# A change to a kernel

A Trainium2 kernel in raw Bass. Each change is traced through the code before it is run; then its result is given, and at the end why.

## The inputs

From the reference program:

~~~python
D_MODEL = 1024
BATCH = 1
SEQ = 128
DEPTH = 2
DEC_BATCH = 1
DEC_SEQ = 256
PAST_LEN = 128
GRID_W = 64
N_EVEN = (DEPTH + 1) // 2
N_ODD = DEPTH // 2
NORM_EPS = 1e-6
ROPE_BASE = 10000.0
HA = 4
DKA = 128
DVA = 128
GLA_CHUNK = 16
HB = 4
DKB = 128
DVB = 128
MLSTM_CHUNK = 64
HQ_C = 8
HKV_C = 2
G_C = HQ_C // HKV_C
HD_C = 64
WINDOW = 128
BAND_BLOCK = 128
H_D = 8
D_CQ = 384
D_C = 256
NOPE = 64
ROPE = 32
VD = 64
Q_BLOCK = 128
D_FF = -(-8 * D_MODEL // (3 * 256)) * 256
MIX_EVEN = HA * DVA + HB * DVB
MIX_ODD = HQ_C * HD_C + H_D * VD
EVEN_SPLITS = (HA * DKA, HA * DKA, HA * DKA, HA * DVA, HA * DVA, HB * DKB, HB * DKB, HB * DVB, HB * DVB, 4 * HB)
ODD_SPLITS = (HQ_C * HD_C, HKV_C * HD_C, HKV_C * HD_C, D_CQ, D_C, ROPE)
P_EVEN = sum(EVEN_SPLITS)
P_ODD = sum(ODD_SPLITS)
F32 = jnp.float32
kernel_name = 'hybrid_diffusion_prefix_trunk_step'
~~~

The reference program's inputs, by name, type and shape:

~~~text
x_prompt: float32 [1, 128, 1024]
x_sample: float32 [1, 256, 1024]
state_hgrn: float32 [1, 1, 2, 4, 128, 128]
state_mlstm_c: float32 [1, 1, 2, 4, 128, 128]
state_mlstm_n: float32 [1, 1, 2, 4, 128]
state_mlstm_m: float32 [1, 1, 2, 4]
cache_swa_k: float32 [1, 1, 128, 2, 64]
cache_swa_v: float32 [1, 1, 128, 2, 64]
cache_mla_ckv: float32 [1, 1, 128, 256]
cache_mla_krope: float32 [1, 1, 128, 32]
c: float32 [1, 1024]
c_ctx: float32 [1024]
w_in_even: float32 [1, 1024, 4624]
hgrn_lower_bounds: float32 [2, 2, 512]
hgrn_norm_g: float32 [1, 128]
mlstm_gate_bias: float32 [1, 4, 4]
mlstm_norm_g: float32 [1, 128]
w_out_even: float32 [1, 1024, 1024]
w_in_odd: float32 [1, 1024, 1440]
swa_sink: float32 [1, 8]
mla_q_norm_g: float32 [1, 384]
mla_w_uq: float32 [1, 384, 768]
mla_kv_norm_g: float32 [1, 256]
mla_w_uk: float32 [1, 256, 512]
mla_w_uv: float32 [1, 256, 512]
w_out_odd: float32 [1, 1024, 1024]
ada_w: float32 [2, 1024, 6144]
ada_b: float32 [2, 6144]
norm1_g: float32 [2, 1024]
norm2_g: float32 [2, 1024]
ffn_w1: float32 [2, 1024, 2816]
ffn_w3: float32 [2, 1024, 2816]
ffn_w2: float32 [2, 2816, 1024]
final_norm_g: float32 [1024]
~~~

## The kernel

This version passes the check below. Parts that the changes do not touch are left out, as marked.

~~~python
from contextlib import ExitStack
import numpy as np
import concourse.bass as bass
from concourse import mybir
F32 = mybir.dt.float32
F32R = mybir.dt.float32r
BF16 = mybir.dt.bfloat16
I32 = mybir.dt.int32
ALU = mybir.AluOpType
ACT = mybir.ActivationFunctionType
AX = mybir.AxisListType
P = 128
# ... lines 13 to 15 left out
TL = 256
T = TC + TL
# ... lines 18 to 25 left out
TK = T + P
BIG = 1e30
TURN_LAG, VALUE_LAG = 2, 3
PR = 3
# ... lines 30 to 41 left out
for _name, _k in (("ident", 128), ("ones", 128), ("levels", 8 * 128),
# ... lines 43 to 45 left out
NCONST = _n
# ... lines 47 to 50 left out
NALL = _n
def shape_constants():
    out = np.zeros((P, NALL), np.float32)
# ... lines 54 to 56 left out
    put("ident", np.eye(P, dtype=np.float32))
    put("ones", np.ones((P, P), np.float32))
    pos = np.arange(TL)
    rows, cols = (pos // 64).astype(np.float32), (pos % 64).astype(np.float32)
    for name, d, n in (("swa", 64, 2), ("mla", 32, 4)):
        ax, half = d // 2, d // 4
        inv = (10000.0 ** (-np.arange(0, ax, 2, dtype=np.float32) / ax)).astype(np.float32)
        cos, sin = np.zeros((d, TL), np.float32), np.zeros((d, TL), np.float32)
        turn = np.zeros((d, d), np.float32)
        for a, at in ((0, rows), (1, cols)):
# ... lines 67 to 92 left out
VADA, VADA_UP = ADA_PLACES["ffn0"], 12
VADA_AT_UP = {3 + 3 * n // 2: n for n in range(VADA_UP)}
VADA_AT_DOWN = {n: VADA_UP + n for n in range(VADA - VADA_UP)}
def ada_units(place):
    at = 0
    for name, n in ADA_PLACES.items():
        if name == place:
# ... lines 100 to 105 stand in the diff
    add = lambda name, n, kt, cols, first=0: units.extend((name, first + i, kt, cols) for i in range(n))
    def ada(place, first=0, end=None):
        units.extend((f"ada{n // 24}", n % 24, 2, 1024) for n in ada_units(place)[first:end])
    ada("start", 0, 6)
    add("in0", 1, DT, 256)
    ada("start", 6)
    add("in0", 5, DT, 256, 1)
# ... lines 113 to 151 left out
def build(nc, I, O):
    units = plan_units()
    RAW, SPLIT = 3, 2
    number = {(n, i): u for u, (n, i, _, _) in enumerate(units)}
    native = [n.startswith("ada") for n, _, _, _ in units]
    split_units = [u for u in range(len(units)) if not native[u]]
    split_index = {u: s for s, u in enumerate(split_units)}
    native_index = {u: s for s, u in enumerate(u for u in range(len(units)) if native[u])}
    ctx = ExitStack()
    with ctx:
        def sb(name, shape, dt=F32):
            return ctx.enter_context(nc.sbuf_tensor(name, shape, dt))
        def sem(name):
            return ctx.enter_context(nc.semaphore(name))
        X = sb("X", [P, DT, T])
        h_hi = sb("h_hi", [P, DT, T], F32R)
        h_lo = sb("h_lo", [P, DT, T], F32R)
        raw = [sb(f"raw{i}", [P, 2048]) for i in range(RAW)]
        w_hi = [sb(f"w_hi{i}", [P, 2048], F32R) for i in range(SPLIT)]
        w_lo = [sb(f"w_lo{i}", [P, 2048], F32R) for i in range(SPLIT)]
        const = sb("const", [P, NCONST])
        vec = sb("vec", [P, NROWS])
        ada_b_col = sb("ada_b_col", [P, 96])
        cond = sb("cond", [P, DT, 32])
        ada_row = sb("ada_row", [P, 2, 256])
        mod = sb("mod", [P, 2, 48, 2])
        gain = sb("gain", [P, 4, DT, 2])
        lb = sb("lb", [P, 8])
        oml = sb("oml", [P, 8])
        bound_exp = sb("bound_exp", [P, 3, 8])
        row_in = sb("row_in", [1, 32])
        rowb = sb("rowb", [P, 32])
        m0_col = sb("m0_col", [4, 2])
        sq = sb("sq", [P, 2, T])
# ... lines 186 to 192 stand in the diff
                return [phase.enter_context(nc.sbuf_tensor(n, s, dt)) for n, s, dt in tensors]
        xtok, vec_rows, ada_rows = overlay([
            ("xtok", [P, NCH, D], F32), ("vec_rows", [P, P], F32), ("ada_rows", [96, P], F32)])
        HB = [P, H, T]
        (q, PFSI, kf, kb, SF, PX, Qd, Kd, Am, S0, C0, va, vb, ga, E67, qm, km, tot, cols) = overlay(
            [("q", HB, F32), ("PFSI", [P, 2, H, T], F32)] + [(n, HB, F32) for n in ("kf", "kb", "SF", "PX", "Qd", "Kd")]
            + [("Am", [P, NCH, H, P], F32), ("S0", [P, 2, H, P], F32), ("C0", [P, 2, H, P + 1], F32),
               ("va", [P, NCH, 512], F32), ("vb", [P, NCH, H, P + 1], F32), ("ga", [P, NCH, 512], F32),
               ("E67", [P, 2, 512], F32), ("qm", HB, F32), ("km", HB, F32), ("tot", [P, 2, H], F32),
# ... lines 202 to 217 stand in the diff
        y_all = vada_raw[:].rearrange("p a b -> p (a b)")
        y_tok = y_all[:, 0:NCH * D].rearrange("p (c e) -> p c e", c=NCH)
        y_g = y_all[:, NCH * D:NCH * D + D]
        y_rstd = sq[:, 0, 0:NCH]
        def cst(name):
            a, k = CONSTS[name]
            return const[:, a:a + k] if a < NCONST else const_odd[:, a - NCONST:a - NCONST + k]
        ident, ones = cst("ident"), cst("ones")
# ... lines 226 to 256 left out
        two_banks = [ctx.enter_context(nc.psum_tensor(f"banks{i}", [P, 1024], F32)) for i in range(4)]
        bank = [two_banks[i // 2][:, i % 2 * 512:i % 2 * 512 + 512] for i in range(8)]
        class Ring:
# ... lines 260 to 263 left out
            def fill(self, pe, key):
                m = self.at[key] = len(self.at)
                if m >= self.n:
                    pe.wait_ge(self.free[m % self.n], m // self.n)
                return self.places[self.banks[m % self.n]]
# ... lines 269 to 279 left out
        score = Ring("score", [0, 1], two_banks)
# ... lines 281 to 283 left out
        S = {}
# ... lines 285 to 299 left out
        signal("roped", "cq_sq", "cq_rstd", "cq_t", "cqhi", "cq_ready", "ckv_ready", "cache_ready", "odd_sent",
               "neg_max", "p_ready", "pv_hi", "masks_ready")
# ... lines 302 to 304 left out
        pieces = {u: (2 if n.startswith("up") else 6 if n == "uq" else 3 if n == "out1" else 4 if n == "in1" and i < 2 else 1)
                  for u, (n, i, _, _) in enumerate(units)}
# ... lines 307 to 315 left out
        def mix_part(h, tile):
            kind, part, j = tile
            base = 0 if kind == "swa" else 4
# ... lines 319 to 324 left out
            mm.then_inc(S["half_used"], 1)
        jobs = []
        for kind in ("swa", "mla"):
            jobs += [(kind, "ctx", (2 * g, 2 * g + 1), 0, 0, P) for g in range(2)]
            jobs += [(kind, "lat", (j,), t, P, T) for j in range(4) for t in (1, 2)]
        job_tile = [(kind, part, pairs[0] // 2 if part == "ctx" else pairs[0]) for kind, part, pairs, _, _, _ in jobs]
        ends = [(n == 0 or job_tile[n - 1] != job_tile[n], n == len(jobs) - 1 or job_tile[n + 1] != job_tile[n])
# ... lines 332 to 339 stand in the diff
        ring_place = {s: n % SPLIT for n, s in enumerate(ring_units)}
        former = {s: ring_units[n - SPLIT] for n, s in enumerate(ring_units) if n >= SPLIT}
        def high(s):
            return w_hi[ring_place[s]] if s in ring_place else x_hi
        def low_part(s):
            return w_lo[ring_place[s]] if s in ring_place else x_lo
        lo_need = [0]
# ... lines 347 to 349 left out
        def _(pe):
# ... lines 351 to 353 left out
            def three(out, terms, first=True, last=True):
                for j, (s_hi, s_lo, m_hi, m_lo) in enumerate(terms):
# ... lines 356 to 367 left out
            def features(key, u, c, k_tiles=DT, x=(h_hi, h_lo), n=T):
                out = dense.fill(pe, key)[:, 0:n]
# ... lines 370 to 374 left out
            def first_features(keys, u, ready, first=0, end=DT):
                if first == 0:
                    first_outs[:] = [dense.fill(pe, key)[:, 0:T] for key in keys]
                for k in range(first, end):
                    unit_ready(u, k)
                    pe.wait_ge(S["h_ready"], ready + k + 1)
                    for i, out in enumerate(first_outs):
# ... lines 382 to 386 left out
            def tokens(key, u, c, n, chunk, k_tiles=DT, x=(h_hi, h_lo), out=None, more=False, last=True):
                bk = dense.fill(pe, key) if out is None else out[0]
# ... lines 389 to 394 left out
                for j, (s_hi, s_lo, m_hi, m_lo) in enumerate(terms):
# ... lines 396 to 404 left out
            def half_rows(j):
                u, i = number[("in0", j)], j % 2
                for c in range(NCH):
                    if i == 0:
                        halves_out[c] = dense.fill(pe, ("in0v", j // 2, c))
# ... lines 410 to 423 left out
            def turn(ring, key, parts):
                bk = ring.fill(pe, key)
                for at, src in parts:
                    rows, cols = src.shape
                    tr = pe.transpose(bk[0:cols, at:at + rows], src, const[0:rows, 0:rows])
                tr.then_inc(ring.done, 1)
            def strips(out, i, w):
                for k in range(2):
                    for g in range(4):
                        mm = pe.matmul(out[32 * g:32 * g + 32, 0:256], cond[:, 2 * i + k, :], w[:, k, 256 * g:256 * g + 256],
                                       start=i == 0 and k == 0, stop=i == 3 and k == 1, skip_group_check=True)
                return mm
            ada_out = [None]
            def ada_bank(n):
                if n % 4 == 0:
                    ada_out[0] = adas.fill(pe, ("ada", n // 4))
# ... lines 440 to 449 left out
            def columns_to(end):
                while columns_made[0] < end:
# ... lines 452 to 454 left out
                    for j in range(2):
                        tr = pe.transpose(out[:, j * P:j * P + P], ada_row[:, p % 2, j * P:j * P + P], ident)
                    tr.then_inc(adas.done, 1)
# ... lines 458 to 548 left out
            def level(i):
                pe.wait_ge(S["level_ready"], i + 1)
                for c in range(NCH):
                    out = misc.fill(pe, ("level", i, c))
                    k_side, q_side = (km, q) if i == 0 else (Kd, Qd)
                    for h in range(H):
                        mm = pe.matmul(out[:, h * P:(h + 1) * P], k_side[:, h, c * P:(c + 1) * P],
                                       q_side[:, h, c * P:(c + 1) * P], start=h == 0, stop=h == H - 1,
                                       skip_group_check=True)
                    mm.then_inc(misc.done, 1)
            def gate_step(j):
# ... lines 560 to 570 left out
                elif j == 9:
# ... lines 572 to 574 left out
                    for d, tri, order in ((0, tri_f, (0, 1, 2)), (1, tri_b, (0, 2, 1))):
                        for i, c in enumerate(order):
                            o = out[:, (c * 2 + d) * 4:(c * 2 + d) * 4 + 4]
                            if i == 2:
                                pe.matmul(o, ones, LF[:, order[1], d, :], start=False, stop=False,
                                          skip_group_check=True)
                            mm = pe.matmul(o, tri, LF[:, c, d, :], start=d == 0 and c == 0, stop=True,
                                           skip_group_check=True)
# ... lines 583 to 591 left out
            def hgrn_end(j):
# ... lines 593 to 596 left out
                elif j == 15:
                    for i, c in enumerate((0, 0, 1, 2)):
                        misc.was_read(pe, ("kfin", i))
                        out = misc.fill(pe, ("kv", i))
                        for h in range(H):
                            mm = pe.matmul(out[:, h * P:(h + 1) * P], kt4[i][:, h * P:(h + 1) * P],
                                           va[:, c, h * P:(h + 1) * P], start=h == 0, stop=h == H - 1,
                                           skip_group_check=True)
# ... lines 605 to 696 left out
            out = mix.fill(pe, "n_out")
            mix.was_read(pe, ("X", 2 * H))
            pe.transpose(out[0:8, 0:P], C_new[:, :, P], ident).then_inc(mix.done, 1)
# ... lines 700 to 710 left out
            first_features([("qc", 0), ("qc", 1)], in1(0), 24)
            for j in range(2, 4):
                features(("qc", j), in1(1), j % 2 * P)
# ... lines 714 to 719 left out
            def rotate(key, matrix, src):
                out = misc.fill(pe, key)
                pe.matmul(out[:, 0:TL], matrix, src, start=True, stop=True).then_inc(misc.done, 1)
# ... lines 723 to 727 left out
            def norm_of(key, k_tiles, n0):
                out = misc.fill(pe, key)
# ... lines 730 to 737 left out
            for j in range(4):
                dense.was_read(pe, ("qc", j))
                rotate(("rot", j), turn_s, qc[:, j, P:T])
            dense.was_read(pe, ("kc",))
            rotate(("rot", 4), turn_s, kT[:, P:T])
            dense.was_read(pe, ("kr",))
            out = misc.fill(pe, ("rep",))
            pe.matmul(out[:, 0:T], cst("rep")[96:128, :], krr[96:128, :], start=True, stop=True).then_inc(misc.done, 1)
            misc.was_read(pe, ("rep",))
            rotate(("rot", 5), turn_m, kr4[:, P:T])
            pe.wait_ge(S["cache_in"], 16 * 7)
            turn(misc, ("cache",), [(0, cin_k[:]), (P, cin_r[:].rearrange("p a b -> p (a b)")),
                                    (2 * P, cin_c[:, 0:P]), (3 * P, cin_c[:, P:2 * P])])
            modulation("cq")
            pe.wait_ge(S["cq_ready"], 3)
            for i in range(2):
                u = number[("uq", i)]
                for j in range(2):
                    features(("qn", 2 * i + j), u, j * P, 3, (cq_hi, cq_lo))
                features(("qr", i), u, 2 * P, 3, (cq_hi, cq_lo))
            for i in range(2):
                dense.was_read(pe, ("qr", i))
                rotate(("rot", 6 + i), turn_m, qr[:, i, P:T])
            pe.wait_ge(S["ckv_ready"], 2)
            misc.was_read(pe, ("cache",))
            for j in range(4):
                features(("kn", j), number[("uk", j // 2)], j % 2 * P, 2, (ckv_hi, ckv_lo), n=TK)
            for c in range(4):
                for i in range(2):
                    if i == 0:
                        bk = tokens(("vm", c), number[("uv", 0)], 0, 256, c, 2, (ckv_hi, ckv_lo), last=False)
                    else:
                        tokens(("vm", c), number[("uv", 1)], 0, 256, c, 2, (ckv_hi, ckv_lo), out=(bk, 256))
            release[number[("uv", 0)]] = release[number[("uv", 1)]]
            pe.wait_ge(S["cq_t"], 5)
            turn(misc, ("ctx_cache",), [(0, kT[:, 0:P]), (P, ckvf[:, 0, 0:P]), (2 * P, ckvf[:, 1, 0:P]),
                                        (3 * P, kr4[0:32, 0:P])])
            def scores(n, job):
                kind, part, pairs, t, k0, nk = job
                if n == 0:
                    pe.wait_ge(S["roped"], 8)
                    adas.was_read(pe, ("ada", 11))
                    dense.was_read(pe, ("vm", 3))
# ... lines 781 to 794 stand in the diff
                            mm = pe.matmul(both[:, at:at + P], ident_r[:, :], band_r[:, t - 1, :],
                                           start=False, stop=True, skip_group_check=True)
                else:
                    for i, j in enumerate(pairs):
                        for x in range(2):
                            pe.matmul(both[:, 512 * x + i * nk:512 * x + i * nk + nk],
                                      qn[64 * x:64 * x + 64, j, tq], kn[64 * x:64 * x + 64, j, k0:k0 + nk],
                                      start=i == 0, stop=False, skip_group_check=True)
                    for i, j in enumerate(pairs):
# ... lines 804 to 807 left out
                        for x in range(2):
                            h = 2 * j + x
                            r = h % 4 * 32
                            mm = pe.matmul(both[:, 512 * x + i * nk:512 * x + i * nk + nk],
                                           qr[r:r + 32, h // 4, tq], kr4[r:r + 32, k0:k0 + nk],
                                           start=False, stop=True, skip_group_check=True, tile_position=(r, 0))
                mm.then_inc(score.done, 1)
            def turned(n, job):
# ... lines 816 to 826 stand in the diff
                turned_in.was_read(pe, ("pT", n))
                first, last = ends[n]
                if first:
                    pv_bank[0] = pvs.fill(pe, ("pv", job_tile[n]))
                for i, j in enumerate(pairs):
                    at = i * P if part == "ctx" else (t - 1) * P
                    for k in range(nk // P):
                        chunk = k0 // P + k
                        for x in range(2):
                            v = (vt[:, chunk, 64 * x:64 * x + 64] if kind == "swa"
                                 else vm[:, chunk, (2 * j + x) * 64:(2 * j + x) * 64 + 64])
                            mm = pe.matmul(pv_bank[0][64 * x:64 * x + 64, at:at + P], v,
                                           pT[:, n % 2, 384 * x + i * nk + k * P:384 * x + i * nk + (k + 1) * P],
                                           start=k == 0 and at == 0, stop=k == nk // P - 1, skip_group_check=True)
# ... lines 841 to 846 left out
            for n in range(len(jobs) + VALUE_LAG):
                if n < len(jobs):
                    scores(n, jobs[n])
                if 0 <= n - TURN_LAG < len(jobs):
                    turned(n - TURN_LAG, jobs[n - TURN_LAG])
                if n >= VALUE_LAG:
                    values(n - VALUE_LAG, jobs[n - VALUE_LAG])
# ... lines 854 to 860 left out
            out = misc.fill(pe, "y_stat")
            pe.wait_ge(S["sq_ready"], 10)
            for c in range(NCH):
                for i in range(2):
                    mm = pe.matmul(out[:, c:c + 1], sq[:, i, c * P:(c + 1) * P], ones[:, 0:1],
                                   start=c == 0 and i == 0, stop=i == 1, skip_group_check=True)
            mm.then_inc(misc.done, 1)
        @block.sync
        def _(sp):
# ... lines 870 to 875 left out
            for u, (name, i, kt, cols) in enumerate(units):
# ... lines 877 to 898 left out
                elif name == "in1" and i < 2:
                    src = k_first(w["in1"])[:, :, 0:512].rearrange("p k (g j e) -> p k g j e", g=2, j=4)
                    to = dst.rearrange("p k (j g e) -> p k g j e", j=2, g=2)
                    pieces_of = [(to[:, :, g, j], src[:, :, g, 2 * i + j]) for g in range(2) for j in range(2)]
                elif name == "out1":
                    cols = slice(i * 256, i * 256 + 256)
                    swa = w["out1"][0:512, cols].rearrange("(x j e) n -> e x j n", x=2, j=4)
                    pieces_of = [(dst[64 * x:64 * x + 64, 0:4, :], swa[:, x]) for x in range(2)]
# ... lines 907 to 919 left out
                for to, src in pieces_of:
                    if name == "uq" or (name == "in1" and i < 2):
                        with nc.allow_non_contiguous_dma(reason="short runs of heads"):
                            sp.dma_start(to, src).then_inc(raw_in[u % RAW], 16)
                    else:
                        sp.dma_start(to, src).then_inc(raw_in[u % RAW], 16)
        @block.gpsimd
        def _(pool):
# ... lines 928 to 936 left out
            for s, u in enumerate(split_units):
# ... lines 938 to 941 left out
                for at in range(0, n, 512):
                    to = min(at + 512, n)
                    ins = pool.tensor_tensor(low_part(s)[:, at:to], raw[u % RAW][:, at:to],
# ... lines 945 to 947 left out
        def _(act):
            own = [0]
            split_at = [0]
            def step(ins):
                own[0] += 1
                ins.then_inc(S["act_own"], 1)
                act.wait_ge(S["act_own"], own[0])
# ... lines 955 to 975 left out
            def norm(n, base):
# ... lines 977 to 980 left out
                act.activation(rstd[:, 0, :], rstd[:, 0, :], ACT.Exp, scale=-0.5).then_inc(S["rstd_ready"], 1)
# ... lines 982 to 1058 left out
            act.activation(bound_exp[:, 0:2, :], bound_exp[:, 0:2, :], ACT.Exp).then_inc(S["bounds_exp"], 1)
            act.dma_start(const[:, 2 * P:NCONST], I["shape_constants"][:, 2 * P:NCONST]).then_inc(S["rest_in"], 16)
# ... lines 1061 to 1134 left out
            def values_in(j):
                act.wait_ge(S["weights_exp"], j + 1)
                at = 2 * P - 1 if j % 2 == 0 else 0
                act.activation(k_in[:, j % 2, :], k_tok[:, j // 2 * P:(j // 2 + 1) * P], ACT.Copy,
                               scale=weight_in[j][:, at:at + 1]).then_inc(S["k_in_ready"], 1)
# ... lines 1140 to 1143 left out
            def states(j):
                bk = mix.filled(act, ("X", j))
                if j < 2 * H:
# ... lines 1147 to 1149 left out
                    for c in (1, 2):
                        e = act.activation(state_part[:, j % 2, c, :], bk[:, (c - 1) * (P + 1):c * (P + 1)], ACT.Copy,
                                           scale=ss[:, c, d, h:h + 1])
# ... lines 1153 to 1158 left out
            def roots(ap, ready, done, n):
                act.wait_ge(S[ready], n)
                step(act.activation(ap, ap, ACT.Ln, bias=eps_col[:, :], scale=1.0 / P))
                act.activation(ap, ap, ACT.Exp, scale=-0.5).then_inc(S[done], 1)
            def head_high(i):
                bk = mix.filled(act, ("head", i))
                g = vec[:, ROWS["hgrn_norm_g" if i < H else "mlstm_norm_g"][0]:][:, 0:1]
                act.activation(h_hi[:, i, :], bk[:, 0:T], ACT.Copy, scale=g).then_inc(S["hhi_ready"], 1)
            act.wait_ge(S["m_cols"], 2)
            act.activation(em, em, ACT.Exp, scale=-1.0)
            act.activation(ss, ss, ACT.Exp).then_inc(S["m_cols_exp"], 1)
# ... lines 1170 to 1208 left out
            cache = [(cin_k[:], I["cache_swa_k"].rearrange("b n t h e -> (b n t) (h e)")),
                     (vt[:, 3, :], I["cache_swa_v"].rearrange("b n t h e -> (b n t) (h e)")),
                     (cin_c[:], I["cache_mla_ckv"].rearrange("b n t e -> (b n t) e"))]
            cache += [(cin_r[:, i, :], I["cache_mla_krope"].rearrange("b n t e -> (b n t) e")) for i in range(4)]
            adas.filled(act, ("ada", first_vada + VADA // 4 - 1))
            act.dma_start(const_odd[:, :], I["shape_constants"][:, NCONST:NALL]).then_inc(S["odd_in"], 16)
# ... lines 1215 to 1217 left out
            act.activation(ident_r[:, :], ident, ACT.Copy)
            act.wait_ge(S["odd_in"], 16)
            for t in range(2):
                m = act.activation(band_r[:, t, :], cst(f"band{t}"), ACT.Copy)
            m.then_inc(S["masks_ready"], 1)
            end = end_of("uv", 2)
            for j in range(4):
                ahead("in1", j // 2, end)
                evacuate(dense, ("qc", j), qc[:, j, :], lambda b: b[:, 0:T])
            ahead("in1", 2, end)
            evacuate(dense, ("kc",), kT[:, 0:T], lambda b: b[:, 0:T])
            evacuate(dense, ("vc",), vt[:, 0:3, :], lambda b: b[:, 0:T].rearrange("p (c e) -> p c e", c=3))
            for j in range(3):
                ahead("in1", 3 + j // 2, end)
                evacuate(dense, ("cq", j), cqf[:, j, :], lambda b: b[:, 0:T])
            evacuate(dense, ("ckv", 0), ckvf[:, 0, :], lambda b: b[:, 0:T])
            ahead("in1", 5, end)
            evacuate(dense, ("ckv", 1), ckvf[:, 1, :], lambda b: b[:, 0:T])
            evacuate(dense, ("kr",), krr[96:128, :], lambda b: b[96:128, 0:T])
            low_rank = (("cq_norm", cqf, 3), ("ckv_norm", ckvf, 2))
            for i, (key, src, k_tiles) in enumerate(low_rank):
# ... lines 1239 to 1245 left out
            for i, (key, src, k_tiles) in enumerate(low_rank):
                bk = misc.filled(act, key)
                act.activation(rstd[:, i, :], bk[:, 0:T], ACT.Ln, bias=eps_col[:, :], scale=1.0 / (k_tiles * P))\
                    .then_inc(misc.read(key), 1)
            for i, (key, src, k_tiles) in enumerate(low_rank):
                misc.was_read(act, key)
                act.activation(rstd[:, i, :], rstd[:, i, :], ACT.Exp, scale=-0.5).then_inc(S["cq_rstd"], 1)
            evacuate(misc, ("rep",), kr4[:, 0:T], lambda b: b[:, 0:T])
            for k in range(5):
                act.wait_ge(S["cq_t"], k + 1)
                dst, src = (cq_hi[:, k, :], cqf[:, k, :]) if k < 3 else (ckv_hi[:, k - 3, 0:T], ckvf[:, k - 3, :])
                act.activation(dst, src, ACT.Copy).then_inc(S["cqhi"], 1)
            bk = misc.filled(act, ("cache",))
            act.activation(kT[:, T:TK], bk[:, 0:P], ACT.Copy)
            act.activation(kr4[:, T:TK], bk[:, P:2 * P], ACT.Copy)
            act.activation(ckv_hi[:, :, T:TK], bk[:, 2 * P:512].rearrange("p (k t) -> p k t", k=2), ACT.Copy)\
                .then_inc(S["cache_ready"], 1)
            for i in range(2):
                ahead("uq", i, end)
                for j in range(2):
                    evacuate(dense, ("qn", 2 * i + j), qn[:, 2 * i + j, :], lambda b: b[:, 0:T])
                evacuate(dense, ("qr", i), qr[:, i, :], lambda b: b[:, 0:T])
            for j in range(4):
                ahead("uk", j // 2, end)
                evacuate(dense, ("kn", j), kn[:, j, :], lambda b: b[:, :])
            split_to(end)
            for c in range(4):
                evacuate(dense, ("vm", c), vm[:, c, :], lambda b: b[:, :])
            bk = misc.filled(act, ("ctx_cache",))
            act.activation(out_k[:], bk[:, 0:P], ACT.Copy)
            act.activation(out_c[:], bk[:, P:3 * P], ACT.Copy)
            act.activation(out_r[:], bk[:, 3 * P:3 * P + 32], ACT.Copy).then_inc(misc.read(("ctx_cache",)), 1)
            misc.was_read(act, ("ctx_cache",))
            act.dma_start(O[6].rearrange("b n t h e -> (b n t) (h e)"), out_k[:]).then_inc(S["odd_sent"], 16)
            act.dma_start(O[7].rearrange("b n t h e -> (b n t) (h e)"), vt[:, 0, :]).then_inc(S["odd_sent"], 16)
            act.dma_start(O[8].rearrange("b n t e -> (b n t) e"), out_c[:]).then_inc(S["odd_sent"], 16)
            act.dma_start(O[9].rearrange("b n t e -> (b n t) e"), out_r[:]).then_inc(S["odd_sent"], 16)
            for n in range(len(jobs) + VALUE_LAG):
# ... lines 1284 to 1286 left out
                if 0 <= m < len(jobs):
                    w = len(jobs[m][2]) * jobs[m][5]
                    if m >= 2:
                        if ("pv", m - 2) in marks:
                            act.wait_ge(S["half_used"], marks[("pv", m - 2)])
                        else:
                            pvs.filled(act, ("pv", job_tile[m - 2]))
                    both = turned_in.filled(act, ("pT", m))
                    act.activation(sides(pT[:, m % 2, :], w), sides(both[:, :], w), ACT.Copy)\
                        .then_inc(turned_in.read(("pT", m)), 1)
# ... lines 1297 to 1303 stand in the diff
                    both = score.filled(act, ("s", n))
# ... lines 1305 to 1315 stand in the diff
                    bk = pvs.filled(act, ("pv", job_tile[m]))
                    act.activation(mix_part(h_hi, job_tile[m]), mix_bank(bk, job_tile[m]), ACT.Copy)\
                        .then_inc(S["pv_hi"], 1)
            act.wait_ge(S["odd_sent"], 64)
            out_projection(1, 3)
            norm(3, 32)
            split_to(split_index[number[("up1", 2)]] + 1)
# ... lines 1323 to 1325 left out
            step(act.activation(y_rstd, bk[:, 0:NCH], ACT.Ln, bias=eps_col[:, :], scale=1.0 / D))
            act.activation(y_rstd, y_rstd, ACT.Exp, scale=-0.5).then_inc(S["y_rstd_ready"], 1)
# ... lines 1328 to 1330 left out
            step(act.activation(y_tok[:, 0, :], y_tok[:, 0, :], ACT.Copy, scale=y_rstd[:, 0:1]))
# ... lines 1332 to 1337 left out
        def _(dve):
# ... lines 1339 to 1341 left out
            def step(ins):
                own[0] += 1
                ins.then_inc(S["dve_own"], 1)
                dve.wait_ge(S["dve_own"], own[0])
# ... lines 1346 to 1368 left out
            def gains(n):
                l, k = n // 2, 1 + 3 * (n % 2)
                step(dve.tensor_scalar(gain[:, n], mod[:, l, 8 * k:8 * k + 8, :], 1.0, None, ALU.add))
                g = vec[:, ROWS[f"norm{n % 2 + 1}_g"][0] + 8 * l:][:, 0:8]
                step(dve.tensor_tensor(gain[:, n], gain[:, n], g.unsqueeze(2).to_broadcast([P, 8, 2]), ALU.mult))
            def norm(n, base, place):
                l, k = n // 2, 3 * (n % 2)
                def low(m):
                    dve.wait_ge(S["hhi_ready"], base + m + 1)
                    for c, a, b in ((1, 0, TC), (0, TC, T)):
                        ins = dve.scalar_tensor_tensor(h_lo[:, m, a:b], ht[:, m % 2, a:b], mod[:, l, 8 * k + m, c:c + 1],
# ... lines 1380 to 1382 left out
                for m in range(DT):
                    if m >= 2:
                        dve.wait_ge(S["h_ready"], base + m - 1)
                    for c, a, b in ((1, 0, TC), (0, TC, T)):
                        ins = dve.scalar_tensor_tensor(ht[:, m % 2, a:b], X[:, m, a:b], gain[:, n, m, c:c + 1],
                                                       rstd[:, 0, a:b], ALU.mult, ALU.mult)
# ... lines 1389 to 1394 left out
            def add_squares(n, m):
                if m == 0:
                    step(dve.tensor_tensor(sq[:, 0, :], X[:, 0, :], X[:, 0, :], ALU.mult))
                elif m < DT - 1:
                    step(dve.tensor_tensor(sq[:, 1, :], X[:, m, :], X[:, m, :], ALU.mult))
                    ins = dve.tensor_tensor(sq[:, 0, :], sq[:, 0, :], sq[:, 1, :], ALU.add)
                    if m < DT - 2:
                        step(ins)
# ... lines 1403 to 1405 left out
                else:
                    dve.tensor_tensor(sq[:, 1, :], X[:, m, :], X[:, m, :], ALU.mult).then_inc(S["sq_ready"], 1)
            def take_y(m):
# ... lines 1409 to 1412 left out
                dve.tensor_tensor(y_tok[:, :, f], bk[:, 0:T].rearrange("p (c e) -> p c e", c=NCH),
                                  y_g[:, f].unsqueeze(1).to_broadcast([P, NCH, P]), ALU.mult)\
                    .then_inc(misc.read(("y", m)), 1)
            def residual(key, n, l, m, k):
                bk = dense.filled(dve, key)
                for c, a, b in ((1, 0, TC), (0, TC, T)):
                    ins = dve.scalar_tensor_tensor(X[:, m, a:b], bk[:, a:b], mod[:, l, 8 * k + m, c:c + 1],
                                                   X[:, m, a:b], ALU.mult, ALU.add)
# ... lines 1421 to 1423 left out
            def ffn(l):
# ... lines 1425 to 1428 left out
                for f in range(FT):
# ... lines 1430 to 1433 left out
                    dve.tensor_tensor(uf[:, f % 2, :], sa[:, f % 2, :], bk[:, 0:T], ALU.mult)\
# ... lines 1435 to 1461 left out
                    bk = dense.filled(dve, ("x", c, g))
                    dve.tensor_copy(X[:, 4 * g:4 * g + 4, c * P:(c + 1) * P],
                                    bk[:, :].rearrange("p (j t) -> p j t", j=4)).then_inc(dense.read(("x", c, g)), 1)
            bk = misc.filled(dve, "vec")
            dve.tensor_copy(vec[:, :], bk[:, 0:NROWS]).then_inc(misc.read("vec"), 1)
            bk = misc.filled(dve, "ada_b")
            dve.tensor_copy(ada_b_col[:, :], bk[:, 0:96]).then_inc(misc.read("ada_b"), 1)
# ... lines 1469 to 1475 stand in the diff
                add_squares(0, m)
            modulation("start", 4)
            biases_to(2)
            gains(0)
            norm(0, 0, None)
            b0, b1 = col("hgrn_lower_bounds")[:, 0:8], col("hgrn_lower_bounds")[:, 8:16]
            step(dve.tensor_tensor(bound_exp[:, 2, :], b0, b1, ALU.max))
# ... lines 1483 to 1485 left out
            step(dve.tensor_tensor(bound_exp[:, 2, :], bound_exp[:, 0, :], bound_exp[:, 1, :], ALU.add))
            step(dve.reciprocal(bound_exp[:, 2, :], bound_exp[:, 2, :]))
            step(dve.tensor_tensor(lb[:, :], bound_exp[:, 0, :], bound_exp[:, 2, :], ALU.mult))
            step(dve.tensor_scalar(oml[:, :], lb[:, :], -1.0, 1.0, ALU.mult, ALU.add))
# ... lines 1490 to 1494 left out
            step(dve.memset(PX[:], 1.0))
            def odd(t, h, side):
                return t[:, h, :].rearrange("p (n two) -> p n two", two=2)[:, :, side]
            for d, (f, k) in enumerate(((PF, kf), (SI, kb))):
                for h in range(H):
                    j = 4 * d + h
                    dense.was_read(dve, ("in0", 4 + j))
                    step(dve.tensor_scalar(f[:, h, :], f[:, h, :], oml[:, j:j + 1], lb[:, j:j + 1], ALU.mult, ALU.add))
                    step(dve.tensor_scalar(k[:, h, :], f[:, h, :], -1.0, 1.0, ALU.mult, ALU.add))
                    near, far, product = (1, 0, SF) if d == 0 else (0, 1, PX)
                    if d:
                        ins = dve.tensor_tensor(km[:, h, :], kf[:, h, :], kb[:, h, :], ALU.add)
# ... lines 1507 to 1511 left out
                    ins = dve.tensor_tensor(odd(Qd, h, near), odd(q, h, near), odd(f, h, near), ALU.mult)
# ... lines 1513 to 1515 left out
                    step(dve.tensor_tensor(odd(f, h, near), odd(f, h, near), odd(f, h, far), ALU.mult))
            dve.wait_ge(S["rest_in"], 16)
            lv = cst("levels")
            def gate_step(i):
                G5 = G.rearrange("p c (d k h) -> p c d k h", d=2, k=2)
                if i == 1:
                    bk = dense.filled(dve, "gates")
                    dve.tensor_tensor(G, bk[:, 0:48].rearrange("p (c j) -> p c j", c=NCH),
                                      rowb[:, 8:24].unsqueeze(1).to_broadcast([P, NCH, 16]), ALU.add)\
# ... lines 1525 to 1527 left out
                    step(dve.tensor_scalar(LF, G5[:, :, :, 1, :], 0.0, None, ALU.min))
# ... lines 1529 to 1542 left out
            def running_max():
# ... lines 1544 to 1551 left out
                step(ins)
                step(dve.tensor_tensor(row_B, row_B, row_M, ALU.add))
                for d, t in ((0, P - 1), (1, 0)):
                    dve.tensor_copy(m_out[:, d:d + 1], row_B[:, d, t:t + 1]).then_inc(S["rows_m"], 1)
            for i, L in enumerate(LEVELS):
                if i >= 2:
                    misc.filled(dve, ("level", i - 1, 2))
                    halves = lambda t: flat(t).rearrange("p (n two l) -> p n two l", two=2, l=L)
# ... lines 1560 to 1562 left out
                    mul = lambda o, a, b: dve.tensor_tensor(o, a, b, ALU.mult)
# ... lines 1564 to 1568 left out
                    wide = lambda v: v.to_broadcast([P, n, L])
                    mul(sfv[:, :, A, :], sfv[:, :, A, :], wide(fv[:, :, B, L - 1:L]))
                    step(mul(pxv[:, :, B, :], pxv[:, :, B, :], wide(sv[:, :, A, 0:1])))
                    n = 1536 // (2 * L)
                    wide = lambda v: v.to_broadcast([P, n, L])
                    mul(fv[:, :, B, :], fv[:, :, B, :], wide(fv[:, :, A, L - 1:L]))
                    step(mul(sv[:, :, A, :], sv[:, :, A, :], wide(sv[:, :, B, 0:1])))
                for c in range(NCH):
# ... lines 1577 to 1579 left out
                    if i == 0:
                        dve.tensor_tensor(Am[:, c], b3, mask, ALU.mult).then_inc(misc.read(("level", i, c)), 1)
# ... lines 1582 to 1586 left out
            dve.tensor_tensor(PX[:, :, 0:P], PX[:, :, 0:P], kb[:, :, 0:P], ALU.mult).then_inc(S["kfin_ready"], 1)
# ... lines 1588 to 1591 left out
            for o, f in ((Qd, PF), (Kd, SI)):
                dve.tensor_tensor(o[:, :, P:T], q[:, :, P:T], f[:, :, P:T], ALU.mult).then_inc(S["qi_ready"], 1)
            running_max()
            dve.wait_ge(S["state_in"], 16)
            for d in range(2):
                bk = misc.filled(dve, ("kv", 2 + d))
                for h in range(H):
                    ins = dve.scalar_tensor_tensor(S1[:, d, h, :], S0[:, d, h, :], tot[:, d, h:h + 1], bk[:, h * P:(h + 1) * P],
# ... lines 1600 to 1613 left out
            def weights(j):
# ... lines 1615 to 1619 left out
                ins = dve.tensor_tensor(Aw[:, j % 2, :], weight_in[j], bk[:, d * P:d * P + 512], ALU.mult)
# ... lines 1621 to 1624 left out
            def finish(j):
# ... lines 1626 to 1640 left out
                step(dve.tensor_tensor(dn, dn, em[:, :, d, h], ALU.max))
                step(dve.reciprocal(dn, dn))
                for c in range(NCH):
                    if d == 0:
                        ins = dve.tensor_scalar(hm[:, c, h, :], n2[:, c, 0:P], dn[:, c:c + 1], None, ALU.mult)
                    else:
                        ins = dve.scalar_tensor_tensor(hm[:, c, h, :], n2[:, c, 0:P], dn[:, c:c + 1], hm[:, c, h, :],
                                                       ALU.mult, ALU.add)
                ins.then_inc(S["h_done"], 1)
                dve.wait_ge(S["h_done"], j + 1)
            def scale_head(i):
                h = i % H
                for c in range(NCH):
                    if i < H:
                        ins = dve.scalar_tensor_tensor(o_hg[:, c, h, :], o_hg[:, c, h, :], rms_hg[:, c, h:h + 1],
                                                       gate_hg[:, c, h, :], ALU.mult, ALU.mult)
                    else:
                        ins = dve.scalar_tensor_tensor(hm[:, c, h, :], hm[:, c, h, :], rms_ml[:, h, c:c + 1],
                                                       gate_ml[:, c, h, :], ALU.mult, ALU.mult)
                ins.then_inc(S["ht_ready"], 1)
            def head_low(i):
# ... lines 1662 to 1664 left out
                dve.scalar_tensor_tensor(h_lo[:, i, :], bk[:, 0:T], g, h_hi[:, i, :].bitcast(F32), ALU.mult, ALU.subtract)\
# ... lines 1666 to 1701 left out
            def rope(i):
                x = (qc[:, i, P:T] if i < 4 else kT[:, P:T] if i == 4 else kr4[:, P:T] if i == 5
                     else qr[:, i - 6, P:T])
                kind = "swa" if i < 5 else "mla"
# ... lines 1706 to 1708 left out
                dve.tensor_tensor(rt[:, 0, :], x, cst(kind + "_cos"), ALU.mult)
                dve.tensor_tensor(rt[:, 1, :], bk[:, 0:TL], cst(kind + "_sin"), ALU.mult)\
                    .then_inc(misc.read(("rot", i)), 1)
                misc.was_read(dve, ("rot", i))
                dve.tensor_tensor(x, rt[:, 0, :], rt[:, 1, :], ALU.add).then_inc(S["roped"], 1)
# ... lines 1714 to 1718 left out
            for k in range(5):
                i = 0 if k < 3 else 1
                dve.wait_ge(S["cq_rstd"], i + 1)
                src = cqf[:, k, :] if i == 0 else ckvf[:, k - 3, :]
                g = col("mla_q_norm_g", k) if i == 0 else col("mla_kv_norm_g", k - 3)
                dve.scalar_tensor_tensor(src, src, g, rstd[:, i, :], ALU.mult, ALU.mult).then_inc(S["cq_t"], 1)
            for k in range(5):
                dve.wait_ge(S["cqhi"], k + 1)
                if k < 3:
                    dve.tensor_tensor(cq_lo[:, k, :], cqf[:, k, :], cq_hi[:, k, :].bitcast(F32), ALU.subtract)\
                        .then_inc(S["cq_ready"], 1)
                else:
                    dve.tensor_tensor(ckv_lo[:, k - 3, 0:T], ckvf[:, k - 3, :], ckv_hi[:, k - 3, 0:T].bitcast(F32),
# ... lines 1732 to 1736 left out
            dve.tensor_tensor(ckv_lo[:, :, T:TK], bk[:, 2 * P:512].rearrange("p (k t) -> p k t", k=2),
                              ckv_hi[:, :, T:TK].bitcast(F32), ALU.subtract).then_inc(misc.read(("cache",)), 1)
            rope(6)
            rope(7)
            for n in range(len(jobs) + VALUE_LAG):
                if n < len(jobs):
                    kind, part, pairs, t, k0, nk = jobs[n]
                    scale = 64 ** -0.5 if kind == "swa" else 96 ** -0.5
                    np_, nh = len(pairs), 2 * len(pairs)
# ... lines 1746 to 1773 stand in the diff
                    tile = job_tile[n - VALUE_LAG]
                    dve.wait_ge(S["pv_hi"], list(dict.fromkeys(job_tile)).index(tile) + 1)
                    bk = pvs.filled(dve, ("pv", tile))
                    dve.tensor_tensor(mix_part(h_lo, tile), mix_bank(bk, tile), mix_part(h_hi, tile).bitcast(F32),
                                      ALU.subtract).then_inc(pvs.read(("pv", tile)), 1)
            for m in range(DT):
# ... lines 1780 to 1788 left out
            for c in range(1, NCH):
                dve.tensor_scalar(y_tok[:, c, :], y_tok[:, c, :], y_rstd[:, c:c + 1], None, ALU.mult)\
# ... lines 1791 to 1796 left out
_OUTS = [(1, TC, D), (1, TL, D), (1, 1, 2, H, P, P), (1, 1, 2, H, P, P), (1, 1, 2, H, P), (1, 1, 2, H),
         (1, 1, TC, 2, 64), (1, 1, TC, 2, 64), (1, 1, TC, 256), (1, 1, TC, 32)]
def kernel(**inputs):
# ... lines 1800 to 1802 left out
    arrays, I, O = {}, {}, []
    for name in _INS + ["shape_constants"]:
        a = np.ascontiguousarray(inputs[name] if name in inputs else shape_constants())
        arrays[f"in_{name}"] = a
        I[name] = nc.dram_tensor(f"in_{name}", a.shape, mybir.dt.from_np(a.dtype), kind="ExternalInput").ap()
    for i, shape in enumerate(_OUTS):
        O.append(nc.dram_tensor(f"out_{i}", shape, F32, kind="ExternalOutput").ap())
# ... lines 1810 to 1812 left out
~~~

## The check

Each version is built for the chip and then run in the instruction-level simulator with its race detector on. The run must end, and the outputs must be finite and agree with the reference within bounds. A version can fail by a data race, a semaphore race, a deadlock, NaN or inf, wrong values, a read of memory that it has not written, or a refusal by the build. The simulator fills memory that was never written with NaN and refuses most reads of bytes that still belong to an earlier tile. The race detector takes semaphore waits and drains, with what follows from them, as order. Queue order serves between TensorE's matmuls and transposes, except in the row-tile case below; on another engine it does not order a compute instruction's write after an earlier compute instruction's read, whatever the distance. It also counts as data races, when nothing orders them, two engines on one PSUM bank and 32-partition quadrant, reads included; two matmuls from different row tiles of one tiling mode into one bank and quadrant; and two Pool instructions in which different Q7 cores both read or both write the same 16 partitions, the cores being counted from each operand's start partition. A wait on an engine's compute instruction covers its earlier compute instructions. Most reads of SBUF or PSUM bytes last written under another tensor's name are refused, padding included.

## Change 1, to the kernel above

~~~diff
--- before.py
+++ after.py
@@ -100,6 +100,7 @@
             return range(at, at + n)
         at += n
     raise KeyError(place)
+SIDE = 386
 SEAM_UNITS = (("up0", 0), ("in1", 0), ("up1", 0))
 def plan_units():
     units = []
@@ -186,7 +187,7 @@
         rstd = sb("rstd", [P, 2, T])
         ht = sb("ht", [P, 2, T])
         eps_col = sb("eps_col", [P, 1])
-        neg_sink = sb("neg_sink", [P, 8])
+        sink_score = sb("sink_score", [P, 8])
         gates = sb("gates", [P, 178])
         def overlay(tensors):
             with ExitStack() as phase:
@@ -202,16 +203,17 @@
                ("cols", [P, 40], F32)])
         PF, SI = PFSI[:, 0], PFSI[:, 1]
         (const_odd, qc, kT, vt, cqf, ckvf, cq_hi, cq_lo, ckv_hi, ckv_lo, kr4, qn, qr, kn, vm, krr, rt, pr, pT,
-         cin_k, cin_c, cin_r, ident_r, band_r, out_k, out_c, out_r, st) = overlay([
+         cin_k, cin_c, cin_r, ident_r, band_r, out_r, st) = overlay([
             ("const_odd", [P, NALL - NCONST], F32), ("qc", [P, 4, T], F32), ("kT", [P, TK], F32), ("vt", [P, 4, P], F32), ("cqf", [P, 3, T], F32),
             ("ckvf", [P, 2, T], F32), ("cq_hi", [P, 3, T], F32R), ("cq_lo", [P, 3, T], F32R),
             ("ckv_hi", [P, 2, TK], F32R), ("ckv_lo", [P, 2, TK], F32R), ("kr4", [P, TK], F32),
             ("qn", [P, 4, T], F32), ("qr", [P, 2, T], F32), ("kn", [P, 4, TK], F32), ("vm", [P, 4, 512], F32),
-            ("krr", [P, T], F32), ("rt", [P, 2, TL], F32), ("pr", [P, PR, 768], F32), ("pT", [P, 2, 768], F32),
+            ("krr", [P, T], F32), ("rt", [P, 2, TL], F32), ("pr", [P, PR, 2 * SIDE], F32), ("pT", [P, 2, 768], F32),
             ("cin_k", [P, P], F32), ("cin_c", [P, 256], F32), ("cin_r", [P, 4, 32], F32),
             ("ident_r", [P, P], BF16), ("band_r", [P, 2, P], BF16),
-            ("out_k", [P, P], F32), ("out_c", [P, 256], F32), ("out_r", [P, 32], F32), ("st", [P, PR, 5, 4], F32)])
+            ("out_r", [P, 32], F32), ("st", [P, PR, 5, 4], F32)])
         _, x_hi, x_lo = overlay([("below", [P, 22848], F32), ("x_hi", [P, 2048], F32R), ("x_lo", [P, 2048], F32R)])
+        out_k, out_c = cin_k, cin_c
         u_hi, u_lo, sa, uf, vada_raw = overlay([
             ("u_hi", [P, FT, T], F32R), ("u_lo", [P, FT, T], F32R), ("sa", [P, 2, T], F32), ("uf", [P, 2, T], F32),
             ("vada_raw", [P, 2, 2048], F32)])
@@ -332,8 +334,8 @@
                 for n in range(len(jobs))]
         def sides(ap, w):
             return ap.rearrange("p (x n) -> p x n", x=2)[:, :, 0:w]
-        def sinks(ap, pairs):
-            return ap.rearrange("p (x j) -> p x j", x=2)[:, :, pairs[0]:pairs[-1] + 1]
+        def width(job):
+            return job[5] + (job[0] == "swa")
         vada_at_up = {f + 1: n // 4 for f, n in VADA_AT_UP.items() if n % 4 == 3}
         vada_at_down = {min(m + 1, DT - 1): n // 4 for m, n in VADA_AT_DOWN.items() if n % 4 == 3}
         ring_units = [s for s, u in enumerate(split_units) if units[u][:2] not in SEAM_UNITS]
@@ -781,14 +783,19 @@
                     misc.was_read(pe, ("cache",))
                     misc.was_read(pe, ("ctx_cache",))
                     pe.wait_ge(S["masks_ready"], 1)
-                both = score.fill(pe, ("s", n))
+                both, wide = score.fill(pe, ("s", n)), width(job)
                 tq = slice(t * P, (t + 1) * P)
                 if kind == "swa":
                     for i, j in enumerate(pairs):
                         for x in range(2):
-                            mm = pe.matmul(both[:, 512 * x + i * nk:512 * x + i * nk + nk],
-                                           qc[64 * x:64 * x + 64, j, tq], kT[64 * x:64 * x + 64, k0:k0 + nk],
-                                           start=i == 0, stop=t == 0, skip_group_check=True)
+                            pe.matmul(both[:, 512 * x + i * wide:512 * x + i * wide + nk],
+                                      qc[64 * x:64 * x + 64, j, tq], kT[64 * x:64 * x + 64, k0:k0 + nk],
+                                      start=i == 0, stop=t == 0, skip_group_check=True)
+                    for i, j in enumerate(pairs):
+                        for x in range(2):
+                            at = 512 * x + i * wide + nk
+                            mm = pe.matmul(both[:, at:at + 1], ident, sink_score[:, 4 * x + j:4 * x + j + 1],
+                                           start=False, stop=True, skip_group_check=True)
                     if t:
                         for x in range(2):
                             at = 512 * x + (P if t == 1 else 0)
@@ -816,11 +823,12 @@
                 kind, part, pairs, t, k0, nk = job
                 pe.wait_ge(S["p_ready"], n + 1)
                 both = turned_in.fill(pe, ("pT", n))
-                w = len(pairs) * nk
                 for x in range(2):
-                    for i in range(w // P):
-                        at = 384 * x + i * P
-                        tr = pe.transpose(both[:, 512 * x + i * P:512 * x + i * P + P], pr[:, n % PR, at:at + P], ident)
+                    for i in range(len(pairs)):
+                        for k in range(0, nk, P):
+                            at = SIDE * x + i * width(job) + k
+                            to = 512 * x + i * nk + k
+                            tr = pe.transpose(both[:, to:to + P], pr[:, n % PR, at:at + P], ident)
                 tr.then_inc(turned_in.done, 1)
             def values(n, job):
                 kind, part, pairs, t, k0, nk = job
@@ -1297,7 +1305,7 @@
                 if n < len(jobs):
                     kind, part, pairs, t, k0, nk = jobs[n]
                     scale = 64 ** -0.5 if kind == "swa" else 96 ** -0.5
-                    s_, pr_, nh = st[:, n % PR], pr[:, n % PR], 2 * len(pairs)
+                    s_, pr_, wide = st[:, n % PR], pr[:, n % PR], width(jobs[n])
                     act.wait_ge(S["neg_max"], n + 1)
                     if n >= PR:
                         turned_in.filled(act, ("pT", n - PR))
@@ -1305,11 +1313,9 @@
                     for x in range(2):
                         for i in range(len(pairs)):
                             c = x * len(pairs) + i
-                            e = act.activation(pr_[:, 384 * x + i * nk:384 * x + (i + 1) * nk],
-                                               both[:, 512 * x + i * nk:512 * x + (i + 1) * nk], ACT.Exp,
+                            e = act.activation(pr_[:, SIDE * x + i * wide:SIDE * x + (i + 1) * wide],
+                                               both[:, 512 * x + i * wide:512 * x + (i + 1) * wide], ACT.Exp,
                                                scale=scale, bias=s_[:, 1, c:c + 1], accum_out=s_[:, 2, c:c + 1])
-                    if kind == "swa":
-                        e = act.activation(s_[:, 3, 0:nh], s_[:, 3, 0:nh], ACT.Exp)
                     e.then_inc(score.read(("s", n)), 1)
                 m = n - VALUE_LAG
                 if m >= 0 and ends[m][1]:
@@ -1469,7 +1475,7 @@
             bk = misc.filled(dve, "rowb")
             dve.tensor_copy(rowb[:, :], bk[:, 0:32]).then_inc(misc.read("rowb"), 1)
             misc.was_read(dve, "rowb")
-            step(dve.tensor_scalar(neg_sink[:, :], rowb[:, 0:8], -1.0, None, ALU.mult))
+            step(dve.tensor_scalar(sink_score[:, :], rowb[:, 0:8], 64 ** 0.5, None, ALU.mult))
             modulation("start", 2, 4)
             dense.was_read(dve, ("x", NCH - 1, 1))
             for m in range(DT):
@@ -1746,28 +1752,20 @@
                     s_ = st[:, n % PR]
                     two = lambda k: s_[:, k, 0:nh].rearrange("p (x j) -> p x j", x=2)
                     both = score.filled(dve, ("s", n))
-                    step(dve.tensor_reduce(two(0), sides(both[:, :], np_ * nk).rearrange("p x (i k) -> p x i k", i=np_),
+                    step(dve.tensor_reduce(two(0), sides(both[:, :], np_ * width(jobs[n])).rearrange("p x (i k) -> p x i k", i=np_),
                                            AX.X, ALU.max))
-                    if kind == "swa":
-                        step(dve.scalar_tensor_tensor(two(1), two(0), -scale, sinks(neg_sink[:, :], pairs),
-                                                      ALU.mult, ALU.min))
-                        dve.tensor_tensor(two(3), sinks(rowb[:, 0:8], pairs), two(1), ALU.add)\
-                            .then_inc(S["neg_max"], 1)
-                    else:
-                        dve.tensor_scalar(s_[:, 1, 0:nh], s_[:, 0, 0:nh], -scale, None, ALU.mult)\
-                            .then_inc(S["neg_max"], 1)
+                    dve.tensor_scalar(s_[:, 1, 0:nh], s_[:, 0, 0:nh], -scale, None, ALU.mult).then_inc(S["neg_max"], 1)
                 if 1 <= n <= len(jobs):
                     kind, part, pairs, t, k0, nk = jobs[n - 1]
                     np_, nh = len(pairs), 2 * len(pairs)
                     s_ = st[:, (n - 1) % PR]
                     score.was_read(dve, ("s", n - 1))
-                    if kind == "swa":
-                        step(dve.tensor_tensor(s_[:, 2, 0:nh], s_[:, 2, 0:nh], s_[:, 3, 0:nh], ALU.add))
                     step(dve.reciprocal(s_[:, 4, 0:nh], s_[:, 2, 0:nh]))
                     for x in range(2):
                         for i in range(np_):
                             c = x * np_ + i
-                            p = pr[:, (n - 1) % PR, 384 * x + i * nk:384 * x + (i + 1) * nk]
+                            at = SIDE * x + i * width(jobs[n - 1])
+                            p = pr[:, (n - 1) % PR, at:at + nk]
                             ins = dve.tensor_scalar(p, p, s_[:, 4, c:c + 1], None, ALU.mult)
                     ins.then_inc(S["p_ready"], 1)
                 if n >= VALUE_LAG and ends[n - VALUE_LAG][1]:
~~~

### Trace

1. The diff, hunk by hunk.
 - `SIDE = 386`: a new constant, the pitch of one half of a `pr` slot.
 - `neg_sink` [P,8] becomes `sink_score` [P,8].
 - Odd overlay: `pr` goes from 768 to 772 columns per slot, and `out_k` and `out_c` are dropped, then rebound to `cin_k` and `cin_c`.
 - `sinks` is removed and `width(job)` = nk, plus 1 for swa, is added.
 - `scores`: column pitch `wide`, plus one-column sink matmuls into the score banks.
 - `turned`: reads `pr` at the new pitch.
 - ACT: Exp over `wide` columns; the separate sink Exp is gone.
 - DVE setup: `sink_score` is the sink times 8.
 - DVE job loop: wider reduce, one `tensor_scalar` for the negative max, no row 3 of `st`, no sink add, new `pr` pitch.

2. Space. The changed odd overlay loses 128 + 256 floats and gains 3 × 4 = 12, so it shrinks by 372 floats per partition. `x_hi` still sits behind `below` (22848), so nothing moves toward it.

3. Column layout of scores. swa ctx: nk = 128, `wide` = 129, two pairs.
 - Keys lie at 0..127 and 129..256, sinks at 128 and 257, all offset by 512x.
 - swa lat: nk = 384, `wide` = 385, keys 0..383, sink 384. The largest column is 384 of 512, so each x stays in its own bank.
 - mla: `wide` = nk, the former layout.
 - The band add at `P if t == 1 else 0` occurs only for t of 1 or 2, where there is one pair and i = 0, so its columns have not moved.

4. Does the sink matmul accumulate onto stale data? The i = 0 matmul has `start=i == 0`, which by the Trainium skill (PSUM page) clears the written bits of the whole 2 KiB bank over its quadrants. Columns 128 and 257 are named by no key matmul, so their bits are clear when the sink arrives with `start=False`, and it overwrites. The i = 1 key matmul at 129..256 likewise finds clear bits. All outputs span 128 partitions. `start` is not set again in that bank until the next fill.

5. Could the sink matmul collide with the key matmuls? The key matmuls use rows 64x..64x+63 and write bank x only, so the two row tiles never share a bank. The sink uses all 128 rows, a different tiling mode, so it is not a second row tile of one mode. The rule as given names only that pair, and TensorE queue order covers the rest. `mm` is bound to a sink matmul for t = 0 and rebound by the band for t > 0. Either is the last in the queue, so `mm.then_inc(score.done, 1)` covers everything.

6. Sink operand. `ident` is 128×128 fp32 and `sink_score[:, 4*x+j:...+1]` is a [128,1] fp32 moving operand, so out[p] = sink_score[p]. The removed `sinks` split 8 into x = 2, j = 4, which is also index 4x+j. The value is sink·64^0.5, and the swa `scale` is 64^-0.5, so the exponent receives exactly the sink. Who orders the write? `step(dve.tensor_scalar(sink_score...))` is early on DVE, and PE waits `S["roped"]` ≥ 8 at n = 0, an increment DVE issues much later. A wait covers earlier DVE instructions, so this closes.

7. Max and exponent. The reduce takes `sides(both, np_ * width)`: 258 columns split as 2 × 129, or 385 as 1 × 385, all written. The max therefore includes the sink, and `s_[:,1]` = −scale·max, equal to the removed min of −scale·max and −sink. ACT writes `pr` 386x + i·wide for `wide` columns: ctx 0..128 and 129..257, lat 0..384, with x = 1 starting at 386. No overlap; the end is 386 + 385 = 771 of 772. `accum_out` sums keys and sink, which is what the removed `s_[:,2] + s_[:,3]` formed.

8. Normalise, transpose, values. DVE scales `at:at + nk`, and PE transposes `SIDE*x + i*width + k` for k in steps of 128 into 512x + i·nk + k. For ctx these are sources 0, 129, 386, 515 to 0, 128, 512, 640; for lat 0, 128, 256 and 386, 514, 642. The PSUM destinations are the dense ones that `sides(both, w)` copies into `pT` at pitch 384, which `values` reads. The unwritten column 385 is read by nobody.

9. Waits that went with the removed blocks. The removed `step`s ordered the writes of rows 1 and 2.
 - Reduce to `tensor_scalar` on row 0 keeps its `step`.
 - Reciprocal reads row 2 after `score.was_read(dve, ("s", n - 1))`, which now rides on the last Exp and so covers all accumulations.
 - Reciprocal to scale keeps its `step`.
 - DVE writing row 1 at job n = 3: the earlier ACT reader is job 0, whose release DVE awaited in trip 1.
 - Row 4, same-engine write after read: the scaling of job 0 in trip 1 and the reciprocal of job 3 in trip 4 have stepped reduces of trips 2, 3 and 4 between them.
 - At the tail, trip len(jobs) has no reduce, but the previous use of its slot lies three trips back with steps between.

10. Do ACT writes of `pr` and row 2 for job 3 race with job 0's users? `turned_in.filled(act, ("pT", n - PR))` waits for PE's transposes of job 0, which themselves waited `p_ready`, issued after DVE's reciprocal and scaling. Ordered. PSUM: DVE reads the bank, then raises `neg_max`; ACT waits it before reading, and PE refills after ACT's release. No two engines touch the bank at once.

11. Alias `out_k, out_c = cin_k, cin_c`. The cache DMAs fill them; PE waits `cache_in` 16·7 and transposes into ("cache",). ACT takes `misc.filled(act, ("cache",))` before evacuating, so PE's reads are finished before ACT later writes `out_k`. The DMA writes precede through PE's wait. The shapes [P,P] and [P,256] and F32 match, and bytes are read under the tensor name that last wrote them. The sends follow `misc.was_read(act, ("ctx_cache",))`, on the last of three copies, and `odd_sent` ≥ 64 follows before the phase ends. No printed line reads `cin_k` or `cin_c` after the cache turn.

12. Weighing. No step leaves an open fault. The riskiest new access is the `start=False` one-column sink matmul into a bank shared with the keys; it closes by `start=i == 0` on the first key matmul of that bank and by `S["roped"]` ≥ 8 for its operand. The alias is next, closed by `misc.filled(act, ("cache",))`. The forecast is a pass.

Verdict before the run: it passes the check (chance of passing: 91 in 100).

### Result

The version failed with a data race.

~~~text
RaceCondition: Single-core race (core 0)
WRITE(band_r) without proper synchronization with prior op READ(x_hi) which is PE instruction #3284, but this WRITE is only synchronized with PE instructions through #3274.
Prior Instruction I-3928 :  PE Matmult out=[dt.float32@banks0_set:[[1024, 128], [1, 384]]] in=[dt.float32r@h_lo_set:[[3072, 128], [1, 384]], dt.float32r@x_hi_set:[[2048, 128], [1, 128]]] start_tensor_calc=False stop_tensor_calc=False tile_size=(128, 128) tile_position=(0, 0) 
Current Instruction I-8667 : ACT Activation out=[dt.bfloat16@band_r_set+128:[[256, 128], [1, 128]]] in=[dt.float32@const_odd_set+1408:[[1664, 128], [1, 128]], 0, 1, 0] func=ActivationFunctionType.Copy  update:S[masks_ready]++1
~~~

## Trying a fix

The message names ACT's bf16 copy into `band_r` at element 128 (t = 1), unordered after PE #3284, a matmul reading `x_hi`; ACT's waits reach #3274 only. The names share bytes. With `const_odd` 1664 wide, the overlay up to `rt` takes 18304 floats. Formerly `pr` 2304, `pT` 1536, `cin_*` 512, `ident_r` 64 and `band_r` 128 ended at 22848, exactly where `x_hi` begins. The line `("pr", [P, PR, 2 * SIDE], F32)` adds 12, so `band_r` ends past 22848. Step 2 subtracted `out_k` and `out_c`, but they stood behind `band_r`. A repair can keep early writes below 22848. Moving `pT` behind `band_r` leaves `band_r` near 21324 and puts only late `pT` writes on `x_hi`; enlarging `below` would need unshown space. `out_r` and `st`, also on `x_hi`, are written late.

~~~diff
--- before.py
+++ after.py
@@ -203,13 +203,13 @@
                ("cols", [P, 40], F32)])
         PF, SI = PFSI[:, 0], PFSI[:, 1]
-        (const_odd, qc, kT, vt, cqf, ckvf, cq_hi, cq_lo, ckv_hi, ckv_lo, kr4, qn, qr, kn, vm, krr, rt, pr, pT,
-         cin_k, cin_c, cin_r, ident_r, band_r, out_r, st) = overlay([
+        (const_odd, qc, kT, vt, cqf, ckvf, cq_hi, cq_lo, ckv_hi, ckv_lo, kr4, qn, qr, kn, vm, krr, rt, pr,
+         cin_k, cin_c, cin_r, ident_r, band_r, pT, out_r, st) = overlay([
             ("const_odd", [P, NALL - NCONST], F32), ("qc", [P, 4, T], F32), ("kT", [P, TK], F32), ("vt", [P, 4, P], F32), ("cqf", [P, 3, T], F32),
             ("ckvf", [P, 2, T], F32), ("cq_hi", [P, 3, T], F32R), ("cq_lo", [P, 3, T], F32R),
             ("ckv_hi", [P, 2, TK], F32R), ("ckv_lo", [P, 2, TK], F32R), ("kr4", [P, TK], F32),
             ("qn", [P, 4, T], F32), ("qr", [P, 2, T], F32), ("kn", [P, 4, TK], F32), ("vm", [P, 4, 512], F32),
-            ("krr", [P, T], F32), ("rt", [P, 2, TL], F32), ("pr", [P, PR, 2 * SIDE], F32), ("pT", [P, 2, 768], F32),
+            ("krr", [P, T], F32), ("rt", [P, 2, TL], F32), ("pr", [P, PR, 2 * SIDE], F32),
             ("cin_k", [P, P], F32), ("cin_c", [P, 256], F32), ("cin_r", [P, 4, 32], F32),
-            ("ident_r", [P, P], BF16), ("band_r", [P, 2, P], BF16),
+            ("ident_r", [P, P], BF16), ("band_r", [P, 2, P], BF16), ("pT", [P, 2, 768], F32),
             ("out_r", [P, 32], F32), ("st", [P, PR, 5, 4], F32)])
         _, x_hi, x_lo = overlay([("below", [P, 22848], F32), ("x_hi", [P, 2048], F32R), ("x_lo", [P, 2048], F32R)])
~~~

`band_r` ends near 21324, clear of `x_hi`. Only the tail of `pT` crosses 22848, and ACT writes it after `turned_in.filled`, behind PE's reads of `x_hi`. The total does not grow. The moved `cin_*`, `ident_r` and `band_r` now lie in the second slot of `vada_raw`, where `cin_k` already lay, behind the wait on the last `adas` group that `vada_raw` feeds. The left-out guards of that slot and of the next `x_hi` split are the remaining risk. Chance of passing: 88 in 100.

The patched version passed the check.

The pass confirms that the new order clears the race; it was not run on a chip. It cures the fault, adds no wait, and keeps the change, alias included. The guards of `vada_raw` and of the next `x_hi` split rested on left-out lines. The pass reports no race there.

## Why change 1 failed

The rule comes from the code: overlays start at one base, so a tensor's place follows from those listed before it, and `below` alone fixes `x_hi`. Before the change only an exact fit kept the mask copies off it.

A chip could be harmed: the Trainium skill's architecture page calls unsynchronised access by independent engines a real hazard, and mask values could replace weights (not run).

The trace in hindsight. Step 2 went wrong: "it shrinks by 372 floats per partition. `x_hi` still sits behind `below` (22848), so nothing moves toward it." It used a net total and assumed that the removal offset the growth. What counts is the prefix up to each tensor.

The literal 22848 was the clue: summing the old list lands on it exactly, with `const_odd` at 1664: two turn matrices, four tables of 256 columns, `rep` and two bands. The full table is not printed, but the pitch in the message confirms the count.

`SEAM_UNITS` lists `("in1", 0)`, and `first_features([("qc", 0), ("qc", 1)], in1(0), 24)` precedes the `qc` evacuations, while ACT writes `band_r` before them. Step 12's "No step leaves an open fault" falls with step 2. Steps 4, 6 and 11, on the score bank, the sink operand and the alias, hold, and the patched version passed with those lines unchanged.

To carry over. When a tensor grows, shrinks or moves inside an overlay, recompute the start and end of every later tensor against fixed boundaries of the other overlays, such as `below` here. Then check who still reads the bytes newly covered; a smaller net total says nothing about them.
